# A change to a kernel

A Trainium2 kernel in Tile. Each change is traced through the code before it is run; then its result is given, and at the end why.

## The inputs

From the reference program:

~~~python
D_MODEL = 1024
BATCH = 1
SEQ = 2048
DEPTH = 1
CHUNK = 64
D_MIX = D_MODEL
D_A = D_MIX // 2
D_B = D_MIX - D_A
A_HEADS = 4
A_BLOCK = 128
A_HEAD_DIM = D_A // A_HEADS
B_HEADS = 4
B_DK = D_B // 2
B_DV = D_B
B_HEAD_K = B_DK // B_HEADS
B_HEAD_V = B_DV // B_HEADS
B_GATE_RANK = 16
B_GATE_TAU = 16.0
D_FF = 4 * D_MODEL
D_IN = 2 * D_A + 2 * B_DK + 2 * B_DV + B_GATE_RANK
EPS = 1e-6
kernel_name = "hybrid_gmlp_gla_sqrelu_sandwich"
_drawn_inputs = setup_inputs
def setup_inputs(seed: int = 0) -> dict:
    key = jax.random.key(seed)
    ks = jax.random.split(key, 20)
    n = jax.random.normal
    def gain(k, d):
        return 1.0 + 0.05 * n(k, (DEPTH, d), jnp.float32)
    return {
        "x": n(ks[0], (BATCH, SEQ, D_MODEL), jnp.float32),
        "pre_mix_g": gain(ks[1], D_MODEL),
        "w_in": n(ks[2], (DEPTH, D_MODEL, D_IN), jnp.float32) * D_MODEL ** -0.5,
        "gmlp_ln_g": gain(ks[3], D_A),
        "gmlp_ln_b": 0.02 * n(ks[4], (DEPTH, D_A), jnp.float32),
        "gmlp_ws": n(ks[5], (DEPTH, A_HEADS, A_BLOCK, A_BLOCK), jnp.float32) * A_BLOCK ** -0.5,
        "gmlp_bs": 1.0 + 0.1 * n(ks[6], (DEPTH, A_HEADS, A_BLOCK), jnp.float32),
        "gmlp_out_g": gain(ks[7], D_A),
        "gla_gate_w": n(ks[8], (DEPTH, B_GATE_RANK, B_DK), jnp.float32) * B_GATE_RANK ** -0.5,
        "gla_gate_b": 0.5 * n(ks[9], (DEPTH, B_DK), jnp.float32),
        "gla_out_g": gain(ks[10], B_DV),
        "w_out": n(ks[11], (DEPTH, D_MIX, D_MODEL), jnp.float32) * D_MIX ** -0.5,
        "post_mix_g": gain(ks[12], D_MODEL),
        "pre_ff_g": gain(ks[13], D_MODEL),
        "w_ff1": n(ks[14], (DEPTH, D_MODEL, D_FF), jnp.float32) * D_MODEL ** -0.5,
        "w_ff2": n(ks[15], (DEPTH, D_FF, D_MODEL), jnp.float32) * D_FF ** -0.5,
        "post_ff_g": gain(ks[16], D_MODEL),
    }
def setup_inputs(seed=0):
    import zlib
    import numpy as np
    out = dict(_drawn_inputs(seed))
    spreads = {}
    factors = {'gmlp_ln_g': 10.357,
     'gmlp_ln_b': 25.083,
     'gla_out_g': 2.869,
     'gmlp_bs': 3.854,
     'gmlp_out_g': 2.971}
    for name, (base, spread) in spreads.items():
        noise = np.random.default_rng([zlib.crc32(name.encode()), seed]).standard_normal(out[name].shape)
        drawn = base * np.exp(spread * noise) if base else spread * noise
        out[name] = __import__('jax').numpy.asarray(drawn.astype(out[name].dtype))
    for name, factor in factors.items():
        out[name] = (out[name] * factor).astype(out[name].dtype)
    return out
~~~

## The kernel

This version passes the check below. Parts that the changes do not touch are left out, as marked.

~~~python
from contextlib import ExitStack
import numpy as np
import concourse.bass as bass
import concourse.tile as tile
from concourse import mybir
from concourse._compat import with_exitstack
F32 = mybir.dt.float32
F32R = mybir.dt.float32r
U32 = mybir.dt.uint32
AF = mybir.ActivationFunctionType
ALU = mybir.AluOpType
PSUM = bass.MemoryType.PSUM
DRAM = bass.MemoryType.DRAM
P = 128
D = 1024
S = 2048
KT = D // P
DFF = 4 * D
EPS = 1e-6
TB = 512
NB = S // TB
TPB = TB // P
# ... lines 23 to 29 stand in the diff
NP = S // RP
# ... lines 31 to 39 stand in the diff
    "k": [(1280, 256)],
    "g": [(2048, 512)],
    "v": [(512, 512)],
    "u": [(0, 512)],
}
class Jobs:
    def __init__(self):
        self.queue = []
        self.active = []
        self.now = 0
    def add(self, *jobs):
        self.queue.extend(jobs)
    def step(self):
        for j, (fn, most) in enumerate(self.queue):
            if len(self.active) >= 4:
                break
            if sum(x[0] == most for x in self.active) < most:
                self.active.append([most, fn(), 0])
                self.queue.pop(j)
                break
        for x in self.active:
            if x[2] <= self.now:
                wait = next(x[1], None)
                if wait is None:
                    self.active.remove(x)
                else:
                    x[2] = self.now + wait
                return True
        return False
    def tick(self, steps=1):
        self.now += 1
        for _ in range(steps):
            self.step()
    def drain(self):
        while self.queue or self.active:
            if not self.step():
                self.now += 1
@with_exitstack
def trunk(
    ctx: ExitStack, tc, x, xt, pre_mix_g, w_in, ln_g, ln_b, wst, bst, out_g, gate_w, gate_b,
    w_out, post_mix_g, pre_ff_g, w1, w2, post_ff_g, tri, sel, mask, ident_in, out,
):
    nc = tc.nc
    v, a, pe, pool, dma = nc.vector, nc.scalar, nc.tensor, nc.gpsimd, nc.sync
    ctx.enter_context(tc.manual_schedule(engines={mybir.EngineType.PE}))
    cst = ctx.enter_context(tc.tile_pool(name="cst", bufs=1))
    dram = ctx.enter_context(tc.tile_pool(name="dram", bufs=1, space=DRAM))
    ps = ctx.enter_context(tc.tile_pool(name="ps", bufs=4, space=PSUM))
    wp = ctx.enter_context(tc.tile_pool(name="wp", bufs=1, reuse_waits="tile"))
    wqp = ctx.enter_context(ExitStack())
    wq = wqp.enter_context(tc.tile_pool(name="wq", bufs=1, side="right", reuse_waits="tile"))
    bigp = ctx.enter_context(ExitStack())
    big = bigp.enter_context(tc.tile_pool(name="big", bufs=1, reuse_waits="tile"))
    mixp = ctx.enter_context(ExitStack())
    mix = mixp.enter_context(tc.tile_pool(name="mix", bufs=1, side="right", reuse_waits="tile"))
# ... lines 95 to 101 stand in the diff
    dma.dma_start(gpre, pre_mix_g)
    ident = cst.tile([P, P], F32, name="ident")
    outg = cst.tile([P, KT], F32, name="outg")
    fgt = cst.tile([P, KT], F32, name="fgt")
    def slot(name, dt=F32, tag="big"):
# ... lines 107 to 116 stand in the diff
        r = small.tile([P, n], F32, name=f"rs_{name}", tag="rs", bufs=6)
        v.tensor_scalar(r, ss, scale, EPS, ALU.mult, ALU.add)
        pool.tensor_tensor(r, r, mhalf[:, :n], ALU.pow)
        return r
    lng = mix.tile([P, 512], F32, name="lng")
    lnb = mix.tile([P, 512], F32, name="lnb")
    gw = mix.tile([16, 256], F32, name="gw")
    gb = mix.tile([P, 256], F32, name="gb")
    wt = mix.tile([P, 512], F32, name="wt")
    bs = mix.tile([P, 4], F32, name="bs")
    msk = mix.tile([P, P], U32, name="msk")
    trif = mix.tile([P, 260], F32, name="trif")
    trir = mix.tile([P, 260], F32R, name="trir")
    stm = [mix.tile([P, 512], F32, name=f"stm{i}") for i in range(2)]
    qtm = [mix.tile([P, 512], F32, name=f"qtm{i}") for i in range(2)]
    pg = wp.tile([P, D], F32, name="pg", tag="pg")
    def consts():
        dma.dma_start(ident, ident_in)
        dma.dma_start(gw, gate_w)
        dma.dma_start(gb, gate_b.partition_broadcast(P))
        dma.dma_start(msk, mask)
        dma.dma_start(trif[:, 0:256], tri)
        dma.dma_start(trif[:, 256:258], sel)
        dma.dma_start(lng, ln_g.partition_broadcast(P))
        dma.dma_start(lnb, ln_b.partition_broadcast(P))
        dma.dma_start(wt, wst)
        dma.dma_start(bs, bst)
        dma.dma_start(outg, out_g)
        dma.dma_start(fgt, pre_ff_g)
        dma.dma_start(pg, post_mix_g.partition_broadcast(P))
        v.tensor_copy(trir[:, 0:258], trif[:, 0:258])
        v.memset(wt.rearrange("p (h i) -> p h i", h=4)[64:P, :, 0:64], 0.0)
        for s in stm + qtm:
            v.memset(s, 0.0)
    def stage(name):
        return wp.tile([P, 512], F32, name=name, tag="ws", bufs=NS)
    loads = {}
    def load_y(b, k):
        xs = stage(f"xt_{b}_{k}")
        dma.dma_start(xs, xt[k * P:(k + 1) * P, b * TB:(b + 1) * TB])
        hi, lo = slot(f"yh_{b}_{k}", F32R), slot(f"yl_{b}_{k}", F32R)
        a.activation(hi, xs, AF.Copy, scale=gpre[:, k:k + 1])
        v.scalar_tensor_tensor(lo, xs, gpre[:, k:k + 1], hi.bitcast(F32), ALU.mult, ALU.subtract)
        return hi, lo
    def load_w(name, src, cols, k, gain=None):
        st = stage(f"ws_{name}_{k}")
        at = 0
        for c0, c in cols:
            last = dma.dma_start(st[:, at:at + c], src[k * P:(k + 1) * P, c0:c0 + c])
            at += c
        loads[name] = last.ins
        hi = wq.tile([P, 512], F32R, name=f"wh_{name}_{k}", tag="wh", bufs=NW)
        lo = wq.tile([P, 512], F32R, name=f"wl_{name}_{k}", tag="wl", bufs=NW)
        hi, lo, st = hi[:, :at], lo[:, :at], st[:, :at]
        if gain is None:
            a.copy(hi, st)
            split_lo(lo, st, hi)
        else:
            a.activation(hi, st, AF.Copy, scale=gain)
            v.scalar_tensor_tensor(lo, st, gain, hi.bitcast(F32), ALU.mult, ALU.subtract)
        return hi, lo
    def product(name, ks, lhs, rhs, evac, steps=1, before=None):
        pss = None
        for k in ks:
            if before:
                before(k)
            wh, wl = rhs(k)
            lh = [lhs(k, t) for t in range(TPB)]
            if pss is None:
                pss = [bank(f"pp_{name}_{t}", "mm") for t in range(TPB)]
            for t in range(TPB):
                mm3(pss[t][:, :wh.shape[-1]], *lh[t], wh, wl, k == ks[0], k == ks[-1])
            if k == ks[-1]:
                for t in range(TPB):
                    evac(t, pss[t][:, :wh.shape[-1]])
            jobs.tick(steps)
    def stats_x(b):
        ss = mix.tile([P, 2, TPB], F32, name=f"ssx{b}", tag="ssx", bufs=2)
        for t in range(TPB):
            for hf in range(2):
                xr = stage(f"xr_{b}_{t}_{hf}")
                i = b * TPB + t
                dma.dma_start(xr, x[i * P:(i + 1) * P, hf * 512:(hf + 1) * 512])
                a.activation(xr, xr, AF.Square, accum_out=ss[:, hf, t:t + 1])
                if (t, hf) != (TPB - 1, 1):
                    yield
        s1, s2 = ss[:, 0, :], ss[:, 1, :]
        v.tensor_tensor(s1, s1, s2, ALU.add)
        r = mix.tile([P, TPB], F32, name=f"rx{b}", tag="rx", bufs=2)
        v.tensor_scalar(r, s1, 1.0 / D, EPS, ALU.mult, ALU.add)
        pool.tensor_tensor(r, r, mhalf[:, :TPB], ALU.pow)
        rx[b] = r
    jobs = Jobs()
# ... lines 210 to 214 left out
    def put(i, src, part):
        pt = bank(f"pt{i}_{part}")
        for k in range(4):
            pe.transpose(pt[:, k * P:(k + 1) * P], src[:, k * P:(k + 1) * P], ident)
        hi, lo = slot(f"abh{i}_{part}", F32R), slot(f"abl{i}_{part}", F32R)
        a.copy(hi, pt)
        split_lo(lo, pt, hi)
        ab[i, part] = (hi, lo)
    table = None
    def lookup(out_, in_, func, **kw):
        nonlocal table
# ... lines 226 to 229 left out
        r = a.activation(out_, in_, func, **kw)
# ... lines 231 to 234 left out
    def gla(i):
        nonlocal state
        qlr, kk, vb, sg = z.pop(("q", i)), z.pop(("k", i)), z.pop(("vb", i)), z.pop(("g", i))
        p0 = bank(f"lt{i}")
# ... lines 239 to 241 left out
        yield 1
        p1 = bank(f"gt{i}")
        pe.matmul(p1[:, 0:256], lrt, gw, start=True, stop=True)
        xs = mix.tile([P, 256], F32, name=f"xs{i}", tag="xs", bufs=2)
        v.tensor_tensor(xs, p1[:, 0:256], gb, ALU.add)
# ... lines 247 to 250 left out
        v.scalar_tensor_tensor(xs, xs, 0.0, e, ALU.min, ALU.subtract)
# ... lines 252 to 254 left out
        split_lo(lal, xs, lah)
        yield 3
        p2 = bank(f"cm{i}")
        for n, m in ((0, 0), (256, P)):
            pe.matmul(p2[:, n:n + 256], trir[:, m:m + P], lal, start=True, stop=False)
            pe.matmul(p2[:, n:n + 256], trir[:, m:m + P], lah, start=False, stop=True)
        p3 = bank(f"dc{i}")
        for hf in range(2):
            sl = slice(hf * P, (hf + 1) * P)
            pe.matmul(p3[:, 2 * hf:2 * hf + 2], lal[:, sl], trir[:, 256:258], start=True, stop=False)
            pe.matmul(p3[:, 2 * hf:2 * hf + 2], lah[:, sl], trir[:, 256:258], start=False, stop=True)
# ... lines 266 to 269 left out
        lookup(e1, p2[:, 0:256], AF.Exp)
        lookup(e2, p2[:, 0:256], AF.Exp, scale=-1.0)
        lookup(e3, p2[:, 256:512], AF.Exp)
# ... lines 273 to 277 left out
        v.tensor_tensor(ke, kk, e2, ALU.mult)
        pool.tensor_tensor(kd, kk, e3, ALU.mult)
        yield 2
        p4 = bank(f"qk{i}")
# ... lines 282 to 285 left out
        a.copy(kt, p4[:, 256:512])
# ... lines 287 to 289 left out
        a.copy(qv[0:64, :, 0, :], pv[0:64])
        v.tensor_copy(qv[64:P, :, 1, :], pv[64:P])
        yield 1
        p5 = bank(f"sc{i}")
        for hf in range(2):
            sl = slice(hf * 256, (hf + 1) * 256)
            pe.matmul(p5[:, sl], kt[:, hf * P:(hf + 1) * P], qt[:, sl], start=True, stop=True)
        sm = stm[i % 2]
        v.copy_predicated(
            sm.rearrange("p (h i) -> p h i", h=4), msk.unsqueeze(1).broadcast_to([P, 4, P]),
            p5.rearrange("p (h i) -> p h i", h=4),
        )
        before = state
# ... lines 303 to 307 left out
        if i < NT - 1:
            p7 = bank(f"up{i}")
# ... lines 310 to 313 left out
            state = mix.tile([P, 256], F32, name=f"st{i}", tag="st", bufs=2)
            for hf in range(2):
                sl = slice(hf * P, (hf + 1) * P)
                if before is None:
                    v.tensor_copy(state[:, sl], p7[:, sl])
                else:
                    v.scalar_tensor_tensor(state[:, sl], before[:, sl], dec[:, 2 * hf + 1:2 * hf + 2],
                                           p7[:, sl], ALU.mult, ALU.add)
        yield 2
        p6 = bank(f"o{i}")
        for h in range(4):
            hs, hf = slice(h * P, (h + 1) * P), h // 2
            pe.matmul(p6[:, hs], sm[:, hs], vb[:, hs], start=True, stop=before is None)
            if before is not None:
                pe.matmul(p6[:, hs], qt[:, hs], sp[:, hf * P:(hf + 1) * P], start=False, stop=True)
        ss = mix.tile([P, 4], F32, name=f"sso{i}", tag="sso", bufs=2)
        for h in range(4):
            a.activation(jk(i, h), p6[:, h * P:(h + 1) * P], AF.Square,
                         accum_out=ss[:, h:h + 1])
        r = rsqrt(mix, ss, 4, 1.0 / P, f"o{i}")
        for h in range(4):
            hs = slice(h * P, (h + 1) * P)
            v.scalar_tensor_tensor(sg[:, hs], p6[:, hs], r[:, h:h + 1], sg[:, hs], ALU.mult, ALU.mult)
        yield 2
# ... lines 338 to 340 left out
    def spatial(i):
        vv = z["v", i]
        st = mix.tile([P, 6], F32, name=f"bn{i}", tag="bn", bufs=2)
        v.bn_stats(st, vv)
        mv = mix.tile([P, 2], F32, name=f"mv{i}", tag="mv", bufs=2)
        v.bn_aggr(mv, st)
        r = rsqrt(mix, mv[:, 1:2], 1, 1.0, f"v{i}")
        v.scalar_tensor_tensor(vv, vv, mv[:, 0:1], lng, ALU.subtract, ALU.mult)
        v.scalar_tensor_tensor(vv, vv, r, lnb, ALU.mult, ALU.add)
        yield 2
        p0 = bank(f"mixd{i}")
        for h in range(4):
            hs = slice(h * P, (h + 1) * P)
            pe.matmul(p0[:, hs], wt[:, hs], vv[:, hs], start=True, stop=True)
        v.tensor_tensor(
            vv.rearrange("p (h c) -> p h c", h=4), p0.rearrange("p (h c) -> p h c", h=4),
            bs.unsqueeze(2).broadcast_to([P, 4, P]), ALU.add,
        )
        ab[i, 3] = True
    def gate(i):
        u, vv = z.pop(("u", i)), z.pop(("v", i))
        v.tensor_tensor(u, u, vv, ALU.mult)
        ss = mix.tile([P, 1], F32, name=f"ssa{i}", tag="ssa", bufs=2)
        a.activation(vv, u, AF.Square, accum_out=ss)
        r = rsqrt(mix, ss, 1, 1.0 / 512, f"a{i}")
        v.tensor_scalar(u, u, r, None, ALU.mult)
        yield 2
        put(i, u, 0)
    def finish(b, part):
        while b >= 0 and any((i, part) not in ab for i in range(b * TPB, (b + 1) * TPB)):
            if not jobs.step():
                jobs.now += 1
    mm_out = {}
    def out_evac(b, hf):
        def go(t, pst):
            i = b * TPB + t
            if hf == 0:
                h = wp.tile([P, D], F32, name=f"h{i}", tag="h", bufs=4)
                ss = wp.tile([P, 2], F32, name=f"ssm{i}", tag="ssm", bufs=5)
                mm_out[i] = (h, ss)
            h, ss = mm_out[i]
            cs = slice(hf * 512, (hf + 1) * 512)
            a.activation(h[:, cs], pst, AF.Square, accum_out=ss[:, hf:hf + 1])
            v.tensor_tensor(h[:, cs], pst, pg[:, cs], ALU.mult)
        return go
# ... lines 386 to 393 stand in the diff
        r = rsqrt(wp, ss[:, 0:1], 1, 1.0 / D, f"m{i}")
        v.scalar_tensor_tensor(h, h, r, xr, ALU.mult, ALU.add)
        dma.dma_start(h_d[i], h)
        a.activation(xr, h, AF.Square, accum_out=ss[:, 1:2])
        r = rsqrt(wp, ss[:, 1:2], 1, 1.0 / D, f"h{i}")
        a.activation(xr, h, AF.Copy, scale=r)
        yield LATER if i >= NT - 2 else 3
        for hf in range(2):
            pt = bank(f"ht{i}_{hf}")
            for k in range(4):
                c = hf * 512 + k * P
                pe.transpose(pt[:, k * P:(k + 1) * P], xr[:, c:c + P], ident)
            hs = wp.tile([P, 512], F32, name=f"hts{i}_{hf}", tag="hts", bufs=2)
            v.tensor_tensor(
                hs.rearrange("p (k t) -> p k t", k=4), pt.rearrange("p (k t) -> p k t", k=4),
                fgt[:, hf * 4:hf * 4 + 4].unsqueeze(2).broadcast_to([P, 4, P]), ALU.mult,
            )
            dma.dma_start(ht_d[b][:, hf * 4:hf * 4 + 4, t * P:(t + 1) * P],
                          hs.rearrange("p (k t) -> p k t", k=4))
            if hf == 0:
                yield 1
# ... lines 415 to 422 stand in the diff
                finish(b - 1, 2)
        for hf in range(2):
            product(
                f"o{b}_{hf}", [4, 5, 6, 7, 0, 1, 2, 3],
                lambda k, t: tuple(z_[:, row(k % 4)] for z_ in ab[b * TPB + t, k // 4]),
                lambda k: load_w(f"o{b}_{hf}", w_out, [(hf * 512, 512)], k, outg[:, k:k + 1]),
                out_evac(b, hf), steps, lambda k: before(hf, k),
            )
    def y(b):
        def part(k, t):
            if (b, k) not in ys:
                ys[b, k] = load_y(b, k)
            return tuple(z_[:, row(t)] for z_ in ys[b, k])
        return part
    def keep(b, key, func):
        def go(t, pst):
            i = b * TPB + t
            if key in "qk":
                zt = mix.tile([P, pst.shape[-1]], F32, name=f"z{key}_{i}", tag=f"z{key}", bufs=4)
            else:
                zt = slot(f"z{key}_{i}", tag="four" if key == "g" else "big")
            if func is None:
                v.tensor_scalar(zt, pst, rx[b][:, t:t + 1], None, ALU.mult)
            else:
                lookup(zt, pst, func, scale=rx[b][:, t:t + 1])
            z[key, i] = zt
        return go
    def group(b, g, func, before=None):
        product(f"{b}_{g}", range(KT), y(b), lambda k: load_w(f"{b}_{g}", w_in, GROUPS[g], k),
                keep(b, g, func), 2, before)
    for b in range(NB):
        tiles = range(b * TPB, (b + 1) * TPB)
        if b == 0:
            stats = stats_x(0)
            def before_g(k):
                if k >= 4:
                    next(stats, None)
                    next(stats, None)
            group(b, "g", AF.Silu, before_g)
        group(b, "vb", AF.Copy)
        if b == 0:
            with tc.issue_after(loads["0_vb"]):
                consts()
        group(b, "q", None)
        group(b, "k", None)
        if b > 0:
            group(b, "g", AF.Silu, lambda k: finish(b - 1, 1) if k == KT - 1 else None)
        jobs.add(*((lambda i=i: gla(i), 2) for i in tiles))
# ... lines 471 to 476 stand in the diff
            stats = stats_x(b + 1)
            def before_u(k):
                next(stats, None)
                if k > 0:
                    ys[b + 1, k - 1] = load_y(b + 1, k - 1)
            group(b, "u", AF.Gelu_apprx_tanh, before_u)
            ys[b + 1, KT - 1] = load_y(b + 1, KT - 1)
        else:
# ... lines 485 to 538 stand in the diff
        for n in range(2):
            st = wp.tile([P, D], F32, name=f"w1s{p}_{q}_{n}", tag="xr", bufs=4)
            dma.dma_start(st, w1[2 * q + n])
# ... lines 542 to 644 stand in the diff
    def load_f(p, c):
        parts = []
        for kk in range(2):
            fx = wp.tile([P, D], F32, name=f"fx{p}_{c}_{kk}", tag="xr", bufs=4)
            fy = wp.tile([P, D], F32, name=f"fy{p}_{c}_{kk}", tag="xr", bufs=4)
            q = 2 * c + kk
            dma.dma_start(fx, f_d[p][q][:, 0, :])
            dma.dma_start(fy, f_d[p][q][:, 1, :])
# ... lines 653 to 669 stand in the diff
                a.copy(hi, part[name])
# ... lines 671 to 745 stand in the diff
    mid = 64
    tri = np.zeros((P, 256), np.float32)
    tri[:, :P] = np.where((i >= mid) & (j >= mid) & (j <= i), 1 / tau, 0) - np.where(
        (i < mid) & (j > i) & (j < mid), 1 / tau, 0
    )
    tri[:, P:] = np.where(j > i, 1 / tau, 0)
    sel = np.zeros((P, 2), np.float32)
    sel[:mid, 0] = 1 / tau
    sel[:, 1] = 1 / tau
    mask = (j <= i).astype(np.uint32)
    return tri, sel, mask, np.eye(P, dtype=np.float32)
def kernel(x, pre_mix_g, w_in, gmlp_ln_g, gmlp_ln_b, gmlp_ws, gmlp_bs, gmlp_out_g, gla_gate_w, gla_gate_b,
           gla_out_g, w_out, post_mix_g, pre_ff_g, w_ff1, w_ff2, post_ff_g):
    import concourse.bacc as bacc
    from concourse.bass_utils import run_bass_kernel_spmd
    def c(z):
        return np.ascontiguousarray(z)
    x2 = c(np.asarray(x)[0])
    tri, sel, mask, ident = _constants()
    ins = {
        "x": x2,
        "xt": c(x2.T),
        "pre_mix_g": c(np.asarray(pre_mix_g)[0].reshape(KT, P).T),
        "w_in": c(np.asarray(w_in)[0]),
        "ln_g": c(np.asarray(gmlp_ln_g)[0]),
        "ln_b": c(np.asarray(gmlp_ln_b)[0]),
        "wst": c(np.asarray(gmlp_ws)[0].transpose(2, 0, 1).reshape(P, 512)),
        "bst": c(np.asarray(gmlp_bs)[0].T),
        "out_g": c(np.concatenate([np.asarray(gmlp_out_g)[0], np.asarray(gla_out_g)[0]]).reshape(KT, P).T),
        "gate_w": c(np.asarray(gla_gate_w)[0]),
        "gate_b": c(np.asarray(gla_gate_b)[0]),
        "w_out": c(np.asarray(w_out)[0]),
        "post_mix_g": c(np.asarray(post_mix_g)[0]),
        "pre_ff_g": c(np.asarray(pre_ff_g)[0].reshape(KT, P).T),
        "w1": c(np.asarray(w_ff1)[0].reshape(KT, P, DFF // P, P).transpose(2, 1, 0, 3).reshape(DFF // P, P, D)),
        "w2": c(np.asarray(w_ff2)[0]),
        "post_ff_g": c(np.asarray(post_ff_g)[0]),
        "tri": tri,
        "sel": sel,
        "mask": mask,
        "ident": ident,
    }
    nc = bacc.Bacc("TRN2", target_bir_lowering=False, num_devices=1)
    aps = [nc.dram_tensor(f"in_{n}", z.shape, mybir.dt.from_np(z.dtype), kind="ExternalInput").ap()
           for n, z in ins.items()]
    out = nc.dram_tensor("out_0", (S, D), F32, kind="ExternalOutput").ap()
# ... lines 792 to 794 left out
    return r.results[0]["out_0"].reshape(1, S, D)
~~~

## The check

Each version is built for the chip and then run in the instruction-level simulator with its race detector on. The run must end, and the outputs must be finite and agree with the reference within bounds. A version can fail by a data race, a semaphore race, a deadlock, NaN or inf, wrong values, a read of memory that it has not written, or a refusal by the build. The simulator fills memory that was never written with NaN and refuses most reads of bytes that still belong to an earlier tile. Tile gives a tile its slot at its first write; tiles of one tag take their slots in the order in which the code first writes them, while other ready work may be reordered; a deadlock over slots is found when the kernel is built.

## Change 1, to the kernel above

~~~diff
--- before.py
+++ after.py
@@ -23,7 +23,6 @@
 NT = S // P
 NBIG = 36
 NW = 6
-NW1 = 7
 NS = 5
 NQ = 16
 RP = 1024
@@ -31,9 +30,11 @@
 H = RP // 2
 NPAIR = H // P
 NC = NQ // 2
-NSP = 36
+NSP = 34
 LATER = 6
-WINO = (("a11", "b11"), ("a12", "b21"), ("s2", "t2"), ("s3", "t3"), ("a22", "t4"), ("s1", "t1"), ("s4", "b22"))
+WINO = (("a11", "b11", "A"), ("a12", "b21", "B"), ("s2", "t2", "A"), ("s1", "t1", "C"),
+        ("s3", "t3", "A"), ("a22", "t4", "A"), ("s4", "b22", "C"))
+RIGHT = [key for _, key, _ in WINO]
 GROUPS = {
     "vb": [(1536, 512)],
     "q": [(1024, 256), (2560, 16)],
@@ -95,7 +96,8 @@
     h_d = [dram.tile([P, D], F32, name=f"h_d{i}") for i in range(NT)]
     ht_d = [dram.tile([P, KT, TB], F32, name=f"ht_d{b}") for b in range(NB)]
     f_d = [[dram.tile([P, 2, D], F32, name=f"f_d{p}_{q}") for q in range(NQ)] for p in range(NP)]
-    t_d = [{key: dram.tile([P, 2, 2, 512], F32, name=f"t_d{c}_{key}") for _, key in WINO} for c in range(NC)]
+    b_d = [[dram.tile([P, 4, H], F32, name=f"b_d{p}_{k}") for k in range(4)] for p in range(NP)]
+    t_d = [{key: dram.tile([P, 2, 2, 512], F32, name=f"t_d{c}_{key}") for key in RIGHT} for c in range(NC)]
     mhalf = cst.tile([P, 4], F32, name="mhalf")
     v.memset(mhalf, -0.5)
     gpre = cst.tile([P, KT], F32, name="gpre")
@@ -107,10 +109,10 @@
         return big.tile([P, 512], dt, name=name, tag=tag, bufs=4 if tag == "four" else NBIG)
     def split_lo(out_lo, src, hi):
         v.tensor_tensor(out_lo, src, hi.bitcast(F32), ALU.subtract)
-    def mm3(ps, ahi, alo, bhi, blo, start, stop):
-        pe.matmul(ps, ahi, blo, start=start, stop=False)
-        pe.matmul(ps, ahi, bhi, start=False, stop=False)
-        pe.matmul(ps, alo, bhi, start=False, stop=stop)
+    def mm3(ps, ahi, alo, bhi, blo, start, stop, **kw):
+        pe.matmul(ps, ahi, blo, start=start, stop=False, **kw)
+        pe.matmul(ps, ahi, bhi, start=False, stop=False, **kw)
+        pe.matmul(ps, alo, bhi, start=False, stop=stop, **kw)
     def bank(name, tag="mx"):
         return ps.tile([P, 512], F32, name=name, tag=tag)
     def rsqrt(small, ss, n, scale, name):
@@ -386,8 +388,7 @@
     def hpost(i):
         b, t = i // TPB, i % TPB
         h, ss = mm_out.pop(i)
-        po_, tag, n = (f, "acc", 2) if i in (NT - 4, NT - 3) else (wp, "xr", 4)
-        xr = po_.tile([P, D], F32, name=f"xq{i}", tag=tag, bufs=n)
+        xr = wp.tile([P, D], F32, name=f"xq{i}", tag="xr", bufs=4)
         with tc.issue_after(loads[f"{min(b + 1, NB - 1)}_k"]):
             dma.dma_start(xr, x[i * P:(i + 1) * P, :])
         v.tensor_tensor(ss[:, 0:1], ss[:, 0:1], ss[:, 1:2], ALU.add)
@@ -415,8 +416,49 @@
         ab[i, 2] = True
     def row(t):
         return slice(t * P, (t + 1) * P)
-    def out_proj(b, steps=2):
+    def plus(eng, out_, x_, y_):
+        eng.tensor_tensor(out_, x_, y_, ALU.add)
+    def minus(eng, out_, x_, y_):
+        eng.tensor_tensor(out_, x_, y_, ALU.subtract)
+    def sums(p, k):
+        bs_ = []
+        for c in range(2):
+            st = wp.tile([P, D], F32, name=f"hs{p}_{k}_{c}", tag="xr", bufs=4)
+            for n in range(2):
+                dma.dma_start(st[:, n * H:(n + 1) * H], ht_d[2 * p + n][:, k + 4 * c, :])
+            bs_.append((st[:, 0:H], st[:, H:RP]))
+        (b11, b12), (b21, b22) = bs_
+        t1, t2 = (wp.tile([P, 512], F32, name=f"ht{n}_{p}_{k}", tag="hts", bufs=2) for n in (1, 2))
+        yield 1
+        minus(v, t1, b12, b11)
+        minus(v, t2, b22, t1)
+        minus(v, b12, b22, b12)
+        minus(v, b21, b21, t2)
+        for n, t in enumerate((t1, t2, b12, b21)):
+            dma.dma_start(b_d[p][k][:, n, :], t)
+    ht = {}
+    def load_ht(p):
+        for n, key in enumerate(RIGHT):
+            for k in range(4):
+                st = stage(f"hr{p}_{key}_{k}")
+                if key[0] == "t":
+                    dma.dma_start(st, b_d[p][k][:, int(key[1]) - 1, :])
+                else:
+                    dma.dma_start(st, ht_d[2 * p + int(key[2]) - 1][:, k + 4 * (int(key[1]) - 1), :])
+                pair = []
+                for part in ("h", "l"):
+                    if 8 * n + 2 * k < NBIG:
+                        pair.append(slot(f"h{part}{p}_{key}_{k}", F32R))
+                    else:
+                        pair.append(fr.tile([P, H], F32R, name=f"h{part}{p}_{key}_{k}", tag="ht", bufs=20))
+                hi, lo = ht[p, key, k] = pair
+                a.copy(hi, st)
+                split_lo(lo, st, hi)
+                yield
+    def out_proj(b, steps=2, also=None):
         def before(hf, k):
+            if also:
+                also(hf, k)
             if k == 0:
                 finish(b, 0)
             if k == 3:
@@ -471,6 +513,8 @@
         if b > 0:
             out_proj(b - 1)
             jobs.add(*((lambda i=i - TPB: hpost(i), 3) for i in tiles))
+        if b == NB - 1:
+            jobs.add(*((lambda k=k: sums(0, k), 1) for k in range(4)))
         group(b, "v", AF.Gelu_apprx_tanh)
         jobs.add(*((lambda i=i: spatial(i), 4) for i in tiles))
         if b < NB - 1:
@@ -485,54 +529,22 @@
             group(b, "u", AF.Gelu_apprx_tanh)
         finish(b, 3)
         jobs.add(*((lambda i=i: gate(i), 4) for i in tiles))
-    out_proj(NB - 1, 4)
-    mixp.close()
-    bigp.close()
-    wqp.close()
-    f1p = ctx.enter_context(ExitStack())
-    wf = f1p.enter_context(tc.tile_pool(name="wf", bufs=1, side="right", reuse_waits="tile"))
-    f = f1p.enter_context(tc.tile_pool(name="f", bufs=1, reuse_waits="tile"))
-    fr = f1p.enter_context(tc.tile_pool(name="fr", bufs=1, side="right", reuse_waits="tile"))
+    fr = None
+    right = load_ht(0)
+    def ahead(hf, k):
+        nonlocal fr
+        if hf == 1 and k == 4:
+            mixp.close()
+            fr = frp.enter_context(tc.tile_pool(name="fr", bufs=1, side="right", reuse_waits="tile"))
+        if hf == 0 and k >= 4:
+            next(right)
+            next(right)
+        if hf == 1:
+            for _ in range(3):
+                next(right, None)
+    frp = ctx.enter_context(ExitStack())
+    out_proj(NB - 1, 4, ahead)
     jobs.add(*((lambda i=i: hpost(i), 4) for i in tiles))
-    ht = {}
-    def plus(eng, out_, x_, y_):
-        eng.tensor_tensor(out_, x_, y_, ALU.add)
-    def minus(eng, out_, x_, y_):
-        eng.tensor_tensor(out_, x_, y_, ALU.subtract)
-    def right_sums(part, t1, t2):
-        def one():
-            minus(pool, t1, part["b12"], part["b11"])
-            minus(v, t2, part["b22"], t1)
-            part["t1"], part["t2"] = t1, t2
-        def three():
-            part["t3"] = part["b12"]
-            minus(pool, part["t3"], part["b22"], part["b12"])
-        def four():
-            part["t4"] = part["b21"]
-            minus(v, part["t4"], part["b21"], part["t2"])
-        return {"t2": one, "t3": three, "t4": four}
-    RIGHT = [key for _, key in WINO]
-    def load_ht(p, ks):
-        parts, steps = {}, {}
-        for k in ks:
-            part = parts[k] = {}
-            for c in range(2):
-                st = wp.tile([P, D], F32, name=f"hs{p}_{k}_{c}", tag="xr", bufs=4)
-                for n in range(2):
-                    dma.dma_start(st[:, n * H:(n + 1) * H], ht_d[2 * p + n][:, k + 4 * c, :])
-                part[f"b{c + 1}1"], part[f"b{c + 1}2"] = st[:, 0:H], st[:, H:RP]
-            steps[k] = right_sums(part, stage(f"t1_{p}_{k}"), stage(f"t2_{p}_{k}"))
-        for key in RIGHT:
-            for k in ks:
-                if key in steps[k]:
-                    steps[k][key]()
-            for k in ks:
-                po_, tag = (fr, "hta") if k < 2 else (f, "htb")
-                hi = po_.tile([P, H], F32R, name=f"hh{p}_{k}_{key}", tag=tag, bufs=28)
-                lo = po_.tile([P, H], F32R, name=f"hl{p}_{k}_{key}", tag=tag, bufs=28)
-                a.copy(hi, parts[k][key])
-                split_lo(lo, parts[k][key], hi)
-                ht[p, key, k] = (hi, lo)
     lhs = {}
     def prep(p, q):
         w = []
@@ -542,103 +554,121 @@
             w += [st[:, 0:512], st[:, 512:D]]
         part = dict(zip(("a11", "a12", "a21", "a22"), w))
         s1, s2 = (stage(f"s{p}_{q}_{j}") for j in range(2))
-        plus(pool, s1, part["a21"], part["a22"])
-        minus(pool, s2, s1, part["a11"])
+        plus(v, s1, part["a21"], part["a22"])
+        minus(v, s2, s1, part["a11"])
         part["s1"], part["s2"] = s1, s2
-        for name, _ in WINO:
+        for name, _, _ in WINO:
             if name == "s3":
                 part["s3"] = part["a21"]
-                minus(pool, part["s3"], part["a11"], part["a21"])
+                minus(v, part["s3"], part["a11"], part["a21"])
             if name == "s4":
                 part["s4"] = part["a12"]
-                minus(pool, part["s4"], part["a12"], s2)
-            hi = wf.tile([P, 512], F32R, name=f"wh_{p}_{q}_{name}", tag="wh", bufs=NW1)
-            lo = wf.tile([P, 512], F32R, name=f"wl_{p}_{q}_{name}", tag="wl", bufs=NW1)
+                minus(v, part["s4"], part["a12"], s2)
+            hi = wq.tile([P, 512], F32R, name=f"wh_{p}_{q}_{name}", tag="wh", bufs=NW)
+            lo = wq.tile([P, 512], F32R, name=f"wl_{p}_{q}_{name}", tag="wl", bufs=NW)
             a.copy(hi, part[name])
             split_lo(lo, part[name], hi)
             lhs[p, q, name] = hi, lo
     def ff1(p, q):
-        if (p, q, "a11") not in lhs:
-            prep(p, q)
-        banks = {}
-        def part(name, key, ks):
-            hi, lo = lhs[p, q, name]
-            if name not in banks:
-                banks[name] = bank(f"pf{p}_{q}_{name}", "mm")
-            for k in ks:
+        prep(p, q)
+        banks, begun = {}, set()
+        def prod(n):
+            name, key, chain = WINO[n]
+            hi, lo = lhs.pop((p, q, name))
+            if chain not in banks:
+                banks[chain] = bank(f"pf{p}_{q}_{chain}", "mm")
+            for k in range(4):
                 sl = slice(k * P, (k + 1) * P)
-                mm3(banks[name], hi[:, sl], lo[:, sl], *ht[p, key, k], k == 0, k == 3)
-        def prod(n):
-            name, key = WINO[n]
-            if name not in banks:
-                part(name, key, range(4))
+                mm3(banks[chain], hi[:, sl], lo[:, sl], *ht[p, key, k], k == 0 and chain not in begun, k == 3,
+                    skip_group_check=True)
+            begun.add(chain)
             jobs.tick(2)
-            return banks[name]
-        po_, tag, n = (f, "tst", 2) if (p, q) == (0, 0) else (wp, "h", 4)
-        ux = po_.tile([P, D], F32, name=f"ux{p}_{q}", tag=tag, bufs=n)
-        uy = po_.tile([P, D], F32, name=f"uy{p}_{q}", tag=tag, bufs=n)
-        u1, u4, u2, u3 = ux[:, 0:H], ux[:, H:RP], uy[:, 0:H], uy[:, H:RP]
-        def square(x_):
-            a.activation(x_, x_, AF.Relu)
+            return banks[chain]
+        if (p, q) == (0, 0):
+            u1, u4, u2, u3 = (slot(f"u{n}", tag="four") for n in range(4))
+            joined = None
+        else:
+            joined = [wp.tile([P, D], F32, name=f"u{n}{p}_{q}", tag="h", bufs=4) for n in "xy"]
+            u1, u4, u2, u3 = (x_[:, n * H:(n + 1) * H] for x_ in joined for n in range(2))
+        def square(x_, from_):
+            a.activation(x_, from_, AF.Relu)
             a.activation(x_, x_, AF.Square)
-        if q == 0:
-            for ks in ((0, 1), (2, 3)):
-                for name, key in WINO[:4]:
-                    part(name, key, ks)
-        p1 = prod(0)
-        a.copy(u2, p1)
-        p2 = prod(1)
-        plus(v, u1, u2, p2)
-        square(u1)
-        plus(v, u2, u2, prod(2))
-        plus(v, u3, u2, prod(3))
-        plus(v, u4, u3, prod(4))
-        square(u4)
-        dma.dma_start(f_d[p][q][:, 0, :], ux)
-        p5 = prod(5)
+        def keep_f(n, x_, y_):
+            if joined:
+                a.dma_start(f_d[p][q][:, n, :], joined[n])
+            else:
+                a.dma_start(f_d[p][q][:, n, 0:H], x_)
+                a.dma_start(f_d[p][q][:, n, H:RP], y_)
+        a.copy(u1, prod(0))
+        yield
+        plus(v, u1, u1, prod(1))
+        square(u1, u1)
+        a.copy(u2, prod(2))
+        p5 = prod(3)
+        a.copy(u3, prod(4))
         plus(v, u3, u3, p5)
-        square(u3)
-        plus(v, u2, u2, p5)
+        square(u3, u3)
+        yield
+        square(u4, prod(5))
+        keep_f(0, u1, u4)
         plus(v, u2, u2, prod(6))
-        square(u2)
-        dma.dma_start(f_d[p][q][:, 1, :], uy)
+        square(u2, u2)
+        keep_f(1, u2, u3)
     def prep_right(q):
         c, kk = q // 2, q % 2
-        w = []
+        part = {}
         for n in range(2):
-            st = wp.tile([P, D], F32, name=f"w2s{q}_{n}", tag="xr", bufs=4)
             i = 2 * q + n
-            dma.dma_start(st, w2[i * P:(i + 1) * P, :])
-            w += [st[:, 0:512], st[:, 512:D]]
-        part = dict(zip(("b11", "b12", "b21", "b22"), w))
-        steps = right_sums(part, stage(f"v1_{q}"), stage(f"v2_{q}"))
+            for m in range(2):
+                st = fr.tile([P, 512], F32, name=f"w2s{q}_{n}_{m}", tag="w2s", bufs=4)
+                dma.dma_start(st, w2[i * P:(i + 1) * P, m * 512:(m + 1) * 512])
+                part[f"b{n + 1}{m + 1}"] = st
+        t1, t2 = stage(f"v1_{q}"), stage(f"v2_{q}")
+        minus(v, t1, part["b12"], part["b11"])
+        minus(v, t2, part["b22"], t1)
+        part["t1"], part["t2"] = t1, t2
         for key in RIGHT:
-            if key in steps:
-                steps[key]()
-            ts = f.tile([P, 2, 512], F32R, name=f"ts{q}_{key}", tag="tst", bufs=2)
-            a.copy(ts[:, 0, :], part[key])
-            split_lo(ts[:, 1, :], part[key], ts[:, 0, :])
-            dma.dma_start(t_d[c][key][:, kk, :, :], ts.bitcast(F32))
-    load_ht(0, (0, 1))
-    prep(0, 0)
-    load_ht(0, (2, 3))
-    for p in range(NP):
-        for q in range(NQ):
-            ff1(p, q)
-            if q == 0:
+            if key == "t3":
+                part["t3"] = part["b12"]
+                minus(v, part["t3"], part["b22"], part["b12"])
+            if key == "t4":
+                part["t4"] = part["b21"]
+                minus(v, part["t4"], part["b21"], t2)
+            hi, lo = (slot(f"t{m}{q}_{key}", F32R, "four") for m in "hl")
+            a.copy(hi, part[key])
+            split_lo(lo, part[key], hi)
+            pool.dma_start(t_d[c][key][:, kk, 0, :], hi.bitcast(F32))
+            pool.dma_start(t_d[c][key][:, kk, 1, :], lo.bitcast(F32))
+    order = [(p, q) for p in range(NP) for q in range(NQ)]
+    now = ff1(*order[0])
+    next(now)
+    for n, (p, q) in enumerate(order):
+        if (p, q) == (0, 5):
+            jobs.add(*((lambda k=k: sums(1, k), 1) for k in range(4)))
+        next(now)
+        if q < NQ - 1:
+            after = ff1(*order[n + 1])
+            next(after)
+            next(now, None)
+        else:
+            next(now, None)
+            if p + 1 < NP:
                 jobs.drain()
-            if q % 2:
-                prep_right((p * NQ + q) // 2)
-            if q == NQ - 1 and p + 1 < NP:
-                jobs.drain()
-                prep(p + 1, 0)
-                load_ht(p + 1, (0, 1))
-                load_ht(p + 1, (2, 3))
-    f1p.close()
+                for _ in load_ht(p + 1):
+                    pass
+                after = ff1(*order[n + 1])
+                next(after)
+        if q == 0:
+            jobs.drain()
+        if q % 2:
+            prep_right((p * NQ + q) // 2)
+        now = after
+    frp.close()
+    bigp.close()
+    wqp.close()
     g = ctx.enter_context(tc.tile_pool(name="g", bufs=1, reuse_waits="tile"))
+    gt = ctx.enter_context(tc.tile_pool(name="gt", bufs=1, side="right", reuse_waits="tile"))
     ga = ctx.enter_context(tc.tile_pool(name="ga", bufs=1, side="right", reuse_waits="tile"))
-    gt = ctx.enter_context(tc.tile_pool(name="gt", bufs=1, side="right", reuse_waits="tile"))
-    gb_ = ctx.enter_context(tc.tile_pool(name="gb", bufs=1, side="right", reuse_waits="tile"))
     pfg = wp.tile([P, D], F32, name="pfg", tag="pg")
     dma.dma_start(pfg, post_ff_g.partition_broadcast(P))
     left, acc = {}, {}
@@ -653,17 +683,17 @@
             parts.append({"a11": fx[:, 0:H], "a12": fx[:, H:RP], "a21": fy[:, 0:H], "a22": fy[:, H:RP]})
         for kk, part in enumerate(parts):
             s1, s2 = (stage(f"r{p}_{c}_{kk}_{j}") for j in range(2))
-            plus(pool, s1, part["a21"], part["a22"])
-            minus(pool, s2, s1, part["a11"])
+            plus(v, s1, part["a21"], part["a22"])
+            minus(v, s2, s1, part["a11"])
             part["s1"], part["s2"] = s1, s2
-        for name, _ in WINO:
+        for name, _, _ in WINO:
             for kk, part in enumerate(parts):
                 if name == "s3":
                     part["s3"] = part["a21"]
-                    minus(pool, part["s3"], part["a11"], part["a21"])
+                    minus(v, part["s3"], part["a11"], part["a21"])
                 if name == "s4":
                     part["s4"] = part["a12"]
-                    minus(pool, part["s4"], part["a12"], part["s2"])
+                    minus(v, part["s4"], part["a12"], part["s2"])
             for kk, part in enumerate(parts):
                 hi = g.tile([P, H], F32R, name=f"sh{p}_{c}_{kk}_{name}", tag="s", bufs=NSP)
                 lo = g.tile([P, H], F32R, name=f"sl{p}_{c}_{kk}_{name}", tag="s", bufs=NSP)
@@ -671,75 +701,81 @@
                 split_lo(lo, part[name], hi)
                 left[p, c, name, kk] = hi, lo
             yield
-    def new_acc(p, n, r):
-        po_, bufs = (ga, 12) if n < 3 else (gb_, 16)
-        acc[p, n, r] = po_.tile([P, 512], F32, name=f"acc{p}_{n}_{r}", tag="acc", bufs=bufs)
-        return acc[p, n, r]
-    def norm(p, i, x_, ss, late):
-        hr = wp.tile([P, D], F32, name=f"hr{i}", tag="h", bufs=4)
-        dma.dma_start(hr, h_d[i])
+    def norm(i, x_, ss, eng):
+        hr = g.tile([P, D], F32, name=f"hr{i}", tag="hr", bufs=2)
+        a.dma_start(hr, h_d[i])
         v.tensor_tensor(ss[:, 0:1], ss[:, 0:1], ss[:, 1:2], ALU.add)
         r = rsqrt(g, ss[:, 0:1], 1, 1.0 / D, f"f{i}")
         for hf in range(2):
             cs = slice(hf * 512, (hf + 1) * 512)
             v.scalar_tensor_tensor(x_[hf], x_[hf], r, pfg[:, cs], ALU.mult, ALU.mult)
-            plus(v if late else pool, hr[:, cs], hr[:, cs], x_[hf])
-            dma.dma_start(out[i * P:(i + 1) * P, cs], hr[:, cs])
-    def square_sum(x_, ss):
-        jq = g.tile([P, 512], F32, name=f"jq{bank_no[0]}", tag="jq", bufs=1)
-        bank_no[0] += 1
+            plus(eng, hr[:, cs], hr[:, cs], x_[hf])
+            a.dma_start(out[i * P:(i + 1) * P, cs], hr[:, cs])
+    def square_sum(name, x_, ss):
+        jq = wp.tile([P, 512], F32, name=f"jq{name}", tag="hts", bufs=2)
         a.activation(jq, x_, AF.Square, accum_out=ss)
-    bank_no = [0]
     def ff2(p, c, ahead):
         last = c == NC - 1
-        sums = {}
-        for n, (name, key) in enumerate(WINO):
+        banks, fin, ss = {}, {}, {}
+        for n, (name, key, chain) in enumerate(WINO):
             tt = gt.tile([P, 2, 2, 512], F32R, name=f"tt{p}_{c}_{key}", tag="tt", bufs=3)
             dma.dma_start(tt.bitcast(F32), t_d[c][key])
             for r in range(NPAIR):
-                if last and n == 0:
-                    for m in range(2):
-                        sums[r, m] = g.tile([P, 2], F32, name=f"ssf{p}_{r}_{m}", tag="ssf", bufs=8)
-                if last and n in (1, 2):
-                    plus(pool, acc[p, n, r], acc[p, n, r], acc[p, 0, r])
-                if last and n in (3, 4):
-                    plus(pool, acc[p, n, r], acc[p, n, r], acc[p, n - 1, r])
-                ps_ = bank(f"po{p}_{c}_{n}_{r}", "mm" if bank_no[0] % 2 else "mx")
-                bank_no[0] += 1
+                begun = (chain, r) in banks
+                if not begun:
+                    banks[chain, r] = bank(f"po{p}_{c}_{chain}_{r}", "mm" if chain == "A" else "mx")
+                ps_ = banks[chain, r]
                 rs = slice(r * P, (r + 1) * P)
                 for kk in range(2):
                     hi, lo = left[p, c, name, kk]
-                    mm3(ps_, hi[:, rs], lo[:, rs], tt[:, kk, 0, :], tt[:, kk, 1, :], kk == 0, kk == 1)
+                    mm3(ps_, hi[:, rs], lo[:, rs], tt[:, kk, 0, :], tt[:, kk, 1, :], kk == 0 and not begun,
+                        kk == 1, skip_group_check=True)
                 if c == 0:
-                    a.copy(new_acc(p, n, r), ps_)
-                else:
-                    plus(v, acc[p, n, r], acc[p, n, r], ps_)
-                if not last:
+                    acc[p, n, r] = ga.tile([P, 512], F32, name=f"acc{p}_{n}_{r}", tag="acc", bufs=28)
+                    a.copy(acc[p, n, r], ps_)
                     continue
                 x_ = acc[p, n, r]
+                if not last:
+                    plus(v, x_, x_, ps_)
+                    continue
                 i, j = p * 2 * NPAIR + r, p * 2 * NPAIR + NPAIR + r
-                late = p == NP - 1 and r >= NPAIR - 2
-                if n == 1:
-                    square_sum(x_, sums[r, 0][:, 0:1])
+                if n == 0:
+                    plus(v, x_, x_, ps_)
+                    plus(v, acc[p, 1, r], acc[p, 1, r], x_)
+                elif n == 1:
+                    fin[r, 0] = wp.tile([P, D], F32, name=f"fin{i}", tag="h", bufs=4)
+                    ss[r, 0] = g.tile([P, 2], F32, name=f"ssf{i}", tag="ssf", bufs=8)
+                    plus(v, fin[r, 0][:, 0:512], x_, ps_)
+                    square_sum(f"{i}_0", fin[r, 0][:, 0:512], ss[r, 0][:, 0:1])
+                elif n == 2:
+                    plus(v, x_, x_, ps_)
+                    plus(v, acc[p, 6, r], acc[p, 6, r], x_)
+                elif n == 3:
+                    plus(v, x_, x_, ps_)
+                    plus(v, acc[p, 4, r], acc[p, 4, r], x_)
                 elif n == 4:
-                    square_sum(x_, sums[r, 1][:, 0:1])
+                    x_ = acc[p, 4, r]
+                    plus(v, x_, x_, ps_)
+                    ss[r, 1] = g.tile([P, 2], F32, name=f"ssf{j}", tag="ssf", bufs=8)
+                    square_sum(f"{j}_1", x_, ss[r, 1][:, 1:2])
                 elif n == 5:
-                    plus(pool, acc[p, 3, r], acc[p, 3, r], x_)
-                    plus(pool, acc[p, 2, r], acc[p, 2, r], x_)
-                    plus(pool, acc[p, 6, r], acc[p, 6, r], acc[p, 2, r])
-                    square_sum(acc[p, 3, r], sums[r, 1][:, 1:2])
-                    norm(p, j, (acc[p, 4, r], acc[p, 3, r]), sums[r, 1], late)
-                elif n == 6:
-                    square_sum(x_, sums[r, 0][:, 1:2])
-                    norm(p, i, (acc[p, 1, r], x_), sums[r, 0], late)
+                    x_ = acc[p, 5, r]
+                    plus(v, x_, x_, ps_)
+                    square_sum(f"{j}_0", x_, ss[r, 1][:, 0:1])
+                    norm(j, (x_, acc[p, 4, r]), ss[r, 1], v if p == NP - 1 else pool)
+                else:
+                    y_ = fin[r, 0]
+                    plus(v, y_[:, 512:D], x_, ps_)
+                    square_sum(f"{i}_1", y_[:, 512:D], ss[r, 0][:, 1:2])
+                    norm(i, (y_[:, 0:512], y_[:, 512:D]), ss[r, 0], v if p == NP - 1 else pool)
             next(ahead, None)
     steps = [(p, c) for p in range(NP) for c in range(NC)]
     for _ in load_f(*steps[0]):
         pass
     for n, pc in enumerate(steps):
-        ahead = load_f(*steps[n + 1]) if n + 1 < len(steps) else iter(())
-        next(ahead, None)
-        ff2(*pc, ahead)
+        later = load_f(*steps[n + 1]) if n + 1 < len(steps) else iter(())
+        next(later, None)
+        ff2(*pc, later)
 def _constants():
     tau = 16.0
     j, i = np.arange(P)[:, None], np.arange(P)[None, :]
~~~

### Trace

1. The diff, hunk by hunk.
 - Constants: `NW1` goes, `NSP` 36→34, `WINO` is reordered with chains A/B/C, `RIGHT` is hoisted.
 - DRAM: new `b_d`; `t_d` is keyed by `RIGHT`.
 - `mm3` gets `**kw`.
 - `hpost`: every `xq` tile now has tag "xr" (4).
 - New `sums` (tags xr, hts; writes `b_d`). `load_ht` becomes a generator (tags "ws", "big", `fr` "ht" 20). `out_proj` gets `also`.
 - `sums(0,k)` jobs are added at b = 3.
 - `ahead` runs `load_ht(0)` inside `out_proj(3)`, closes `mixp` and opens `fr` at hf 1, k 4.
 - `prep`: adds on `v`, weights in `wq` "wh"/"wl" (6).
 - `ff1`: a generator with chained banks; outputs in "four" or "h".
 - `prep_right`: "w2s" (4) and "four"; stores from `pool`.
 - Driver loop and pool closes are reordered. Second layer: `ga` acc 28, chained banks, `norm` with tag hr, `fin` with tag h, `square_sum` in "hts".

2. Algebra of the chains. Bank A holds p1, then p1+s2t2, then +s3t3, then +a22t4. B holds a12·b21. C holds s1t1, then +s4b22. `u1` = p1+p2. `u2` = p1+s2t2 plus final C. `u3` = A after s3t3, plus s1t1. `u4` = final A. These are the old four results. `keep_f(0, u1, u4)` and `keep_f(1, u2, u3)` keep the old layout. `ff2` at c = 7: acc1 gains acc0, acc6 gains acc2, acc4 gains acc3 and `ps_`. Since A and C are cumulative per c, each accumulator sums the matching prefix. It closes.

3. Chain start flags. `k == 0 and chain not in begun` gives one start per bank. Later matmuls without it add where the written-bits are set, as the Trainium skill's page on PSUM states. A chain has its bank to itself, so no other start clears those bits. It closes.

4. "mm" banks in `ff1`. In PE order: A0, B0, C0, then A1 from `next(after)`, then products 5 and 6 of tile 0. Four live banks fit four slots. B1 takes A0's slot, whose last read belongs to product 5. It closes.

5. "wh" has 6 slots for 7 tiles of one `prep`. With no tile of an earlier q still held, the seventh, `s4`, waits for `a11`, read by product 0. When product 0 of the next q runs, only `a22` and `s4` of the current q are still needed, plus up to four new ones. Product 0 needs only its `a11`. It closes.

6. Can `hpost` 12..15 starve "xr"? At tick T, product 0 starts 12 and 13; at T+1, 14 and 15 take the slots of `w1s0_0_*`. Jobs 12 and 13 transpose at T+3 and T+4, which is products 3 and 4, before `prep(0,1)` asks for two "xr" slots. Jobs 14 and 15 wait `LATER` = 6 ticks while holding theirs. It closes.

7. Is `b_d[0]` written before `load_ht` reads it? `gla` 12..15 run from the start of `out_proj(2)`: the printed yields sum to 11 ticks, so the pairs end near ticks 12 and 24, the end of group v. `hpost` 8..11 end about tick 29; `sums` start around tick 25, one at a time. `finish(3, 3)`, the ticks of 4 steps in hf 0 and `finish(3, 0)` follow. The first read of `b_d` is item 8, at hf 1, k 4, by which time all four `sums` have been emitted. It closes, as far as the printed yields go.

8. `load_ht(0)` and the "big" slots. Items are numbered 8 keys-and-k order: items 0..7 are b11 and b21, 8..11 are t2, and so on. Each item takes a hi and a lo. `8 * n + 2 * k < NBIG` sends items 0..17, that is 36 tiles, to "big", and the other 10 items, 20 tiles, to `fr` with 20 slots. "big" also has 36 slots in all.
 In hf 0, `if hf == 0 and k >= 4` takes two items at each of k 4, 5, 6, 7: items 0..7, 16 tiles. In hf 1 `for _ in range(3)` takes three before each k.

9. What else is in "big" during hf 1? `put` does `slot(f"abh{i}_{part}", F32R), slot(f"abl{i}_{part}", F32R)`, default tag "big". Tiles 12..15, parts 0 and 1, hi and lo: 16 slots. (The call that makes part 1 is among the omitted lines 338–340; `put` is the only printed maker of such a pair, and `ab[b * TPB + t, k // 4]` needs that pair.) All are read again in hf 1, in order 4, 5, 6, 7, 0, 1, 2, 3. One part-1 tile holds the four blocks k 4..7, so it is free only after the k = 7 matmuls of hf 1; part 0 only after k = 3.

10. Count at hf 1. Live: 16 ab + 16 from items 0..7 = 32. At k = 4, items 8 and 9 bring it to 36. Item 10's `a.copy(hi, st)` needs a 37th slot. Question: does anything else release one? The y tiles and z tiles are already gone and are not in the 36. Items 0..9 are read by `ff1`, later on PE. So item 10 must wait for PE's hf 1, k = 7.

11. Does PE reach k = 7 meanwhile? ACT and DVE work may be reordered past the blocked copy, so "big" alone does not stop the weights. But each item begins with `st = stage(...)`, tag "ws", `bufs=NS` = 5, and `load_w` begins with `st = stage(f"ws_{name}_{k}")` in the same tag. An item's stage tile is released only once `a.copy` and `split_lo` have read it. `product` calls `before(k)` ahead of `rhs(k)`, so the "ws" first writes in hf 1 are:
 - k 4: items 8, 9, 10, then w4
 - k 5: items 11, 12, 13, then w5
 - k 6: items 14, 15, 16, then w6
 - k 7: items 17, 18, 19, then w7
 Items 8, 9, w4 pass. Items 10, 11, 12, 13 keep four stages, since their hi tiles stand in line for "big". w5 uses the fifth and frees it. Item 14 takes the fifth. Item 15 has none, and w6 comes after it in tag order.

12. The cycle. Item 15's stage waits for any of items 10..14; item 10's copy waits for a "big" slot; that slot waits for PE matmuls hf 1, k = 7; PE, kept in program order by `manual_schedule`, must first do k = 6, which needs w6; w6 waits behind item 15. Could the `fr` pool relieve it? Its first item is 18, later than all of these. Could hf 0 have consumed more? It consumes exactly 8. The cycle is closed by counts alone, with no timing in it.

13. Remaining places. `mixp.close()` at hf 1, k 4 follows `finish(3, 0)` and the gla jobs' end near tick 24, so no later mix tile is created. `prep_right` uses "four" with 4 slots, released by DMA without PE. `a.dma_start` and `pool.dma_start` move equal dtypes, legal for both queues. Adds moved from `pool` to `v` have SBUF operands. None of these is met before step 12.

14. Weighing. The only fault found is the slot cycle between "ws" and "big" in the second half of `out_proj(3)`, certain on every schedule that keeps tag order. It rests on part 1 of `ab` being held in "big", which the only printed maker supports. The forecast is that the build finds a deadlock over slots.

Verdict before the run: it deadlocks (chance of passing: 12 in 100).

### Result

The version deadlocked.

~~~text
DeadlockException: Deadlock detected!
Tile pfg_14087 (needed by I-14088, InstDMACopy from kernel.py::673) is waiting for a slot of tag 'pg' of pool 'wp' (bufs=1); all of that tag's slots are held by pg_213.
Tile hh0_t2_2_7989 (needed by I-7991, InstTensorCopy from kernel.py::455) is waiting for a slot of tag 'big' of pool 'big' (bufs=36); all of that tag's slots are held by abh12_0_7822, abh12_1_6860, abh13_0_7831, abh13_1_6869, abh14_0_7840, abh14_1_7344, abh15_0_7879, abh15_1_7353, abl12_0_7823, abl12_1_6861, abl13_0_7832, abl13_1_6870, abl14_0_7841, abl14_1_7345, abl15_0_7880, abl15_1_7354, hh0_b11_0_7689, hh0_b11_1_7695, hh0_b11_2_7752, hh0_b11_3_7758, hh0_b21_0_7789, hh0_b21_1_7795, hh0_b21_2_7846, hh0_b21_3_7852, hh0_t2_0_7977, hh0_t2_1_7983, hl0_b11_0_7690, hl0_b11_1_7696, hl0_b11_2_7753,  [cut]
Tile xq14_8346 (needed by I-8347, InstDMACopy from kernel.py::393) is waiting for a slot of tag 'xr' of pool 'wp' (bufs=4); all of that tag's slots are held by w1s0_0_0_8251, w1s0_0_1_8253, xq12_8306, xq13_8319.
Tile w2s1_0_0_9053 (needed by I-9054, InstDMACopy from kernel.py::624) is waiting for a slot of tag 'w2s' of pool 'fr' (bufs=4); all of that tag's slots are held by w2s0_0_0_8711, w2s0_0_1_8713, w2s0_1_0_8715, w2s0_1_1_8717.
Tile hr0_t1_3_8057 (needed by I-8058, InstDMACopy from kernel.py::445) is waiting for a slot of tag 'ws' of pool 'wp' (bufs=5); all of that tag's slots are held by hr0_t1_0_8021, hr0_t1_1_8027, hr0_t1_2_8051, hr0_t2_2_7987, hr0_t2_3_8015.
If the tiles on a line above must be live at the same time, raise bufs= for their tag or give some of them another tag.
  line 828, in kernel: with tile.TileContext(nc) as tc:
~~~

## Trying a fix

Steps 10 to 12 found this: `hh0_t2_2` (item 10) waits for "big", `hr0_t1_3` (item 15) for "ws". A repair must keep blocked items below `NS` = 5 ahead of each weight. Pacing `ahead` does so without SBUF; `NBIG` or `NS` would need space.

~~~diff
--- before.py
+++ after.py
@@ -541,8 +541,9 @@
             next(right)
         if hf == 1:
-            for _ in range(3):
-                next(right, None)
+            next(right)
     frp = ctx.enter_context(ExitStack())
     out_proj(NB - 1, 4, ahead)
+    for _ in right:
+        pass
     jobs.add(*((lambda i=i: hpost(i), 4) for i in tiles))
     lhs = {}
~~~

Before w7 only items 10 and 11 hold "ws"; the k = 7 matmuls free 8 "big" slots, enough for items 10 to 13. Items 14 and 15 then wait for k = 3, leaving three stages for w3. Items 16 to 27 follow all weights. Job ticks stay unchanged. The remaining risk is a hidden fault in the second layer, whose SBUF total is tight, or in the chained banks; the counts there look sound. Chance of passing: 77 in 100.

The patched version passed the check.

The run confirms that pacing `ahead` removes the slot cycle and that the rest of change 1 passes the check; the patched version was not run on a chip. The patch cures the fault for the check. It gives up part of the early staging: items 0 to 15 are still staged inside `out_proj(3)`, while items 16 to 27 now follow its weights. "A repair must keep blocked items below `NS` = 5" is too strong, since a staging tag of their own would also break the cycle.

## Why change 1 failed

The deciding rule comes with the check: tiles of one tag are first written in code order, though other ready work may be reordered. A prefetch blocked on its destination can therefore hold its stage and stop a later weight in the same tag. In the original kernel `load_ht` ran after `out_proj` and `bigp.close()`, into the separate pools `f` and `fr`, so none of its stages came ahead of an `out_proj` weight in tag "ws".

On a chip. The build stops while the instructions are being ordered, so no program exists and nothing reaches a chip.

The trace in hindsight. Steps 8 to 12 decided it, and their counts hold. The patched version changes only the pacing and passes, which bears them out.

Step 4 is false in "B1 takes A0's slot, whose last read belongs to product 5": the slot is not fixed, and B0's frees earlier, since its bank is last read by `plus(v, u1, u1, prod(1))`. Four "mm" slots still suffice.

Step 13 is false in "None of these is met before step 12": `mixp.close()` runs at hf 1, k 4, before items 8 to 10 are issued. This does not change the verdict.

Step 9 rested on omitted lines for the maker of part 1; `abh12_1` and `abl12_1` among the "big" holders settle it. No run tests step 7's finish times separately. The trace named no second fault, and the patched version showed none.

To carry over. When a prefetch is moved into a running phase and shares both a staging tag and a destination tag with it, count the destination slots still held, then check in tag order whether blocked prefetch items can fill the staging tag ahead of the load whose consumer frees those slots.
